# A change to a kernel

A Trainium2 kernel in raw Bass. Each change is traced through the code before it is run; then its result is given, and at the end why.

## The inputs

From the reference program:

~~~python
D_MODEL = 1024
BATCH = 1
SEQ = 256
DEPTH = 2
N_A_LAYERS = DEPTH // 2
N_B_LAYERS = DEPTH - N_A_LAYERS
SSM_EXPAND = 2
D_INNER = SSM_EXPAND * D_MODEL
SSM_HEAD_DIM = 64
SSM_HEADS = D_INNER // SSM_HEAD_DIM
SSM_GROUPS = 4
SSM_STATE = 128
CONV_WIDTH = 4
CHUNK = 256
CONV_DIM = D_INNER + 2 * SSM_GROUPS * SSM_STATE
SSM_IN_DIM = D_INNER + CONV_DIM + SSM_HEADS
MLA_HEADS = 16
QK_NOPE = 64
QK_ROPE = 32
V_HEAD = 64
Q_LORA = 384
KV_LORA = 256
ROPE_BASE = 10000.0
Q_BLOCK = 128
MLA_IN_DIM = Q_LORA + MLA_HEADS * V_HEAD
EPS = 1e-6
MIX_WIDTH = D_MODEL
ATT_WIDTH = MIX_WIDTH // 2
FOURIER_WIDTH = MIX_WIDTH - ATT_WIDTH
N_HEADS = 8
HEAD_DIM = ATT_WIDTH // (2 * N_HEADS)
V_HEAD_DIM = 2 * HEAD_DIM
N_FGROUPS = 4
FGROUP_DIM = FOURIER_WIDTH // N_FGROUPS
IN_COLS = 3 * ATT_WIDTH + FOURIER_WIDTH
D_FF = ((8 * D_MODEL + 3 * 256 - 1) // (3 * 256)) * 256
LN_EPS = 1e-5
SUBLN_EPS = 1e-5
ALPHA = (2.0 * DEPTH) ** 0.25
BETA = (8.0 * DEPTH) ** -0.25
LAMBDA_STD = 0.1
def setup_inputs(seed=0):
    out = dict(first_inputs(seed))
    for name, value in second_inputs(seed + 1).items():
        if name != "x":
            out[name + "_2"] = value
    return out
def setup_inputs(seed=0):
    import zlib
    import numpy as np
    out = dict(_drawn_inputs(seed))
    spreads = {}
    factors = {'g_pre': 4.7,
     'ssm_conv_b': 4.995,
     'ssm_g_out': 7.182,
     'kv_g_in': 8.0,
     'kv_g_latent': 8.0,
     'mla_g_q': 8.0,
     'g_final': 5.251,
     'ln_in_g_2': 5.166,
     'ln_in_b_2': 3.84,
     'lam_params_2': 2.725,
     'subln_g_2': 40.258,
     'b_f_2': 35.855,
     'ln1_g_2': 3.946,
     'ln1_b_2': 3.719,
     'ln2_g_2': 3.865,
     'ln2_b_2': 10.217}
    for name, (base, spread) in spreads.items():
        noise = np.random.default_rng([zlib.crc32(name.encode()), seed]).standard_normal(out[name].shape)
        drawn = base * np.exp(spread * noise) if base else spread * noise
        out[name] = __import__('jax').numpy.asarray(drawn.astype(out[name].dtype))
    for name, factor in factors.items():
        out[name] = (out[name] * factor).astype(out[name].dtype)
    return out
~~~

## The kernel

This version passes the check below. Parts that the changes do not touch are left out, as marked.

~~~python
import math
from contextlib import ExitStack
import numpy as np
import concourse.bass as bass
from concourse import mybir
F32 = mybir.dt.float32
F32R = mybir.dt.float32r
I32 = mybir.dt.int32
ACT = mybir.ActivationFunctionType
ALU = mybir.AluOpType
AX = mybir.AxisListType.X
P = 128
S = 256
T = S // P
# ... lines 15 to 17 left out
D_INNER, SSM_HEADS, SSM_GROUPS, SSM_STATE, SSM_HD = 2048, 32, 4, 128, 64
CONV_DIM, CONV_W = D_INNER + 2 * SSM_GROUPS * SSM_STATE, 4
HPG = SSM_HEADS // SSM_GROUPS
GW = D_INNER // SSM_GROUPS
# ... lines 22 to 34 left out
UW = 2048
RAW, SPL = 3, 4
# ... lines 37 to 50 left out
def unit_plan():
    plan = [("bc", i) for i in range(4)] + [("xs", i) for i in range(8)]
# ... lines 53 to 65 left out
    return plan
Z_SPLITS = {3: 2, 6: 3, 9: 4, 13: 5}
Z_LOWS = {4: 2, 8: 3, 11: 4, 15: 5}
# ... lines 69 to 85 stand in the diff
    GAINED["cq", _i] = ("g_pre1", 4 * _i, 4, Q_LORA)
for _i in range(4):
    GAINED["gate", _i] = ("g_pre1", 4 * (_i % 2), 4, 512)
UNITS = unit_plan()
NU = len(UNITS)
UNIT = {name: n for n, name in enumerate(UNITS)}
# ... lines 92 to 98 left out
def fourier_count(kind, g):
    return F_ORDER.index((kind, g)) + 1
def copied_count(g):
    return sum(1 for k_, _ in F_ORDER[:fourier_count("pq", g)] if k_ == "pq")
def fill_plan():
    plan = [(("x", j), "v") for j in range(4)]
    plan += [(("xs", i), "a") for i in range(8)]
    plan += [(("y", g, j), "v") for g in range(SSM_GROUPS) for j in range(2)]
# ... lines 107 to 126 left out
FILL = {name: n for n, (name, _) in enumerate(FILLS)}
# ... lines 128 to 146 left out
def build(nc, x, wstream, tables, vecs, rows, pos, wsmall, wf, params, out):
    with ExitStack() as ctx:
        def sb(name, shape, dt=F32):
            return ctx.enter_context(nc.sbuf_tensor(name, shape, dt))
        def sem(name):
            return ctx.enter_context(nc.semaphore(name))
        raw = sb("raw", [P, RAW, UW])
        whi = sb("whi", [P, SPL, UW], F32R)
        wlo = sb("wlo", [P, SPL, UW], F32R)
# ... lines 156 to 172 left out
        arena = sb("arena", [P, 13312])
        ps = ctx.enter_context(nc.psum_tensor("ps", [P, 8, 512], F32))
        G = [ps[:, i, :] for i in range(4)]
        X = [ps[:, 4 + i, :] for i in range(2)]
        TP = [ps[:, 6 + i, :] for i in range(2)]
        def bank_of(f):
            return (TP + X)[f] if f < 4 else TP[f % 2]
# ... lines 180 to 202 left out
        ncl, ex, earg = sp[2], sp[3], sp[4][:, 0:32]
# ... lines 204 to 215 left out
        zb = arena[:, 0:4096].rearrange("p (t c) -> p t c", t=T)
        xsb = arena[:, 4096:8192].rearrange("p (t c) -> p t c", t=T)
        cbm = arena[:, 8192:9728].rearrange("p (g c) -> p g c", g=SSM_GROUPS)
# ... lines 219 to 225 stand in the diff
        idr = sb("idr", [P, 32], F32R)
        idf = sb("idf", [P, P], F32R)
        later = sb("later", [P, S], F32R)
        wsm = arena[:, 4096:4608].rearrange("p (k c) -> p k c", k=KT)
        xn = arena[:, 0:2048].rearrange("p (t c) -> p t c", t=T)
        junk = arena[:, 8192:10240].rearrange("p (t c) -> p t c", t=T)
        xsf = arena[:, 1024:2048].rearrange("p (r k c) -> p r k c", r=2, k=2)
        conv = arena[:, 3072:4096].rearrange("p (r c) -> p r c", r=4)
        qb = arena[:, 0:3072].rearrange("p (t c) -> p t c", t=T)
        kb = arena[:, 3072:6144].rearrange("p (t c) -> p t c", t=T)
        vb = arena[:, 6144:8192].rearrange("p (t c) -> p t c", t=T)
        gb = arena[:, 8192:10240].rearrange("p (t c) -> p t c", t=T)
        xn1 = arena[:, 6144:8192].rearrange("p (t c) -> p t c", t=T)
        cn = arena[:, 10240:10752].rearrange("p (t c) -> p t c", t=T)
        qn = arena[:, 10752:11520].rearrange("p (t c) -> p t c", t=T)
        qkr = arena[:, 10240:11264].rearrange("p (r c) -> p r c", r=2)
        smr = arena[:, 11264:12032].rearrange("p (r c) -> p r c", r=2)
        ptr = arena[:, 12032:12800].rearrange("p (r c) -> p r c", r=2)
        rtmp = arena[:, 12800:13312]
        qkt = arena[:, 0:2048].rearrange("p (k c) -> p k c", k=8)
        v2 = arena[:, 2048:3072].rearrange("p (t c) -> p t c", t=T)
        u2 = arena[:, 3072:4096].rearrange("p (t c) -> p t c", t=T)
        cw = arena[:, 4096:5120].rearrange("p (q k) -> p q k", q=2)
        pqr = arena[:, 11776:12800].rearrange("p (r q k) -> p r q k", r=2, q=2)
        dpr = arena[:, 5120:7168].rearrange("p (r c t k) -> p r c t k", r=2, c=2, t=T)
        dar = arena[:, 7168:8192].rearrange("p (r t k) -> p r t k", r=2, t=T)
        dpt = arena[:, 8192:9216].rearrange("p (r k) -> p r k", r=2)
        dsr = arena[:, 9216:10240].rearrange("p (r t k) -> p r t k", r=2, t=T)
        od = arena[:, 10240:11264].rearrange("p (t c) -> p t c", t=T)
        osq = arena[:, 11264:11776]
        wfs = arena[:, 12800:13312]
        sgr = arena[:, 0:1024].rearrange("p (r t c) -> p r t c", r=2, t=T)
        hfr = arena[:, 1024:2048].rearrange("p (r t c) -> p r t c", r=2, t=T)
        xsum = arena[:, 2048:4096].rearrange("p (t c) -> p t c", t=T)
        ws_done, dt_t, narrow_out, krope_psum = (
            sem("ws_done"), sem("dt_t"), sem("narrow_out"), sem("krope_psum"))
        x_in = [sem(f"x_in{t}") for t in range(T)]
# ... lines 263 to 269 stand in the diff
        tp_v, tp_a = sem("tp_v"), sem("tp_a")
        dve_step, act_step, pool_step = sem("dve_step"), sem("act_step"), sem("pool_step")
        const_set = sem("const_set")
# ... lines 273 to 281 left out
        cb_psum, cb_done = sem("cb_psum"), sem("cb_done")
        clh_hi, clh_done, ex_done, bc_psum, e_done, m_done = (
            sem("clh_hi"), sem("clh_done"), sem("ex_done"), sem("bc_psum"), sem("e_done"), sem("m_done"))
        xdt_done, xe_done, int_psum, int_read = (
            sem("xdt_done"), sem("xe_done"), sem("int_psum"), sem("int_read"))
        y_head, dx_done, y_raw, z_copied, z_silu = (
            sem("y_head"), sem("dx_done"), sem("y_raw"), sem("z_copied"), sem("z_silu"))
# ... lines 289 to 315 left out
            def until(self, name, ahead=AHEAD):
                while self.n < min(UNIT[name] + 1 + ahead, NU):
                    self.one(self.n)
                    self.n += 1
        def made(eng, name):
            eng.wait_ge(w_used, UNIT[name] + 1)
# ... lines 322 to 325 left out
        def _(sp):
            def load(u, slot):
                sp.dma_start(raw[:, slot, :], wstream[bass.ds(u, 1)].rearrange("a p n -> p (a n)")
                             ).then_inc(w_loaded[slot], 16)
            for t in range(T):
                sp.dma_start(res[:, t, :], x[t * P:(t + 1) * P, :]).then_inc(x_in[t], 16)
            for u in range(RAW):
                load(u, u)
            rounds = (NU - RAW) // RAW
            with sp.Fori(0, rounds, 1) as i:
                for j in range(RAW):
                    sp.wait_ge(w_lo_v, i * RAW + (j + 1))
                    sp.wait_ge(w_lo_p, i * RAW + (j + 1))
                    load(i * RAW + (RAW + j), j)
            whole = RAW + rounds * RAW
            for u in range(whole, NU):
                sp.wait_ge(w_lo_v, u + 1 - RAW)
                sp.wait_ge(w_lo_p, u + 1 - RAW)
                load(u, u % RAW)
            last = 2 * DEPTH
            for t in range(T):
                for b in range(2):
                    sp.wait_ge(ln_done, 2 * T * last + 2 * t + b + 1)
                    c = slice(b * 512, (b + 1) * 512)
# ... lines 350 to 352 left out
        def _(pe):
            def unit_ready(name):
                u = UNIT[name]
                pe.wait_ge(w_lo_v, u + 1)
                pe.wait_ge(w_lo_p, u + 1)
                return u % SPL
            def first_half_ready(name):
                u = UNIT[name]
                pe.wait_ge(w_lo_v, u + 1)
                return u % SPL
            def rest_ready(name, end):
                if end > UW // 2:
                    pe.wait_ge(w_lo_p, UNIT[name] + 1)
            def tile_products(name, t, ah, al, kts, nks, width, banks, first, last):
                s = first_half_ready(name)
                wh = whi[:, s, 0:nks * width].rearrange("p (k c) -> p k c", k=nks)
# ... lines 369 to 371 left out
                for i, k in enumerate(kts):
# ... lines 373 to 377 left out
                    for b in range(nb):
                        c = slice(b * cw, (b + 1) * cw)
# ... lines 380 to 383 left out
                    for b in range(nb):
                        c = slice(b * cw, (b + 1) * cw)
# ... lines 386 to 388 left out
            def streamed(name, ah, al, kts, nks, width, banks, first, last):
                for t in range(T):
                    mm = tile_products(name, t, ah, al, kts, nks, width, banks[t], first, last)
                mm.then_inc(w_used, 1)
            def turned(name, ah, al, bank, when=None):
                s = first_half_ready(name)
                wh = whi[:, s, :].rearrange("p (k c) -> p k c", k=KT)
                wl = wlo[:, s, :].rearrange("p (k c) -> p k c", k=KT)
                for c in range(2):
                    o = bank[:, c * S:(c + 1) * S]
                    cc = slice(c * P, (c + 1) * P)
# ... lines 400 to 410 left out
                mm.then_inc(w_used, 1)
# ... lines 412 to 430 left out
            def keep_busy(bank, n):
                for _ in range(n):
                    pe.matmul(bank, ones[:, :], ones[:, :].unsqueeze(1).to_broadcast([P, 4, P]),
                              start=True, stop=True)
            def narrow_turn(bank, c0):
                for t in range(T):
                    tr = pe.matmul(bank[:, c0 + t * 32:c0 + (t + 1) * 32], cumt[:, t * P:(t + 1) * P],
# ... lines 438 to 444 stand in the diff
                for j in range(4):
                    bank = bank_of(FILL["x", j])
                    for k in range(2):
# ... lines 448 to 451 left out
            keep_busy(G[3], 3)
# ... lines 453 to 460 left out
            def group_products(g):
                if g < 2:
                    pe.wait_ge((cum_done, clh_done)[g], 1)
                else:
                    pe.wait_ge(cb_done, g - 1)
# ... lines 466 to 472 left out
            for i in range(12):
                if i >= 4:
                    pe.wait_ge(conv_done, 2 * (i - 3))
                name = ("bc", i) if i < 4 else ("xs", i - 4)
# ... lines 477 to 505 left out
            def z_piece(q, k):
                c, i, t = q // 4, q // 2 % 2, q % 2
                if k == 0 and i == 0:
                    if c == 0:
                        pe.wait_ge(conv_done, 2 * (9 + t))
                    elif c < 3:
# ... lines 512 to 517 stand in the diff
                wl = wlo[:, s, :].rearrange("p (k c) -> p k c", k=4)
                h_ = ahi[:, 4 * i + k, t * P:(t + 1) * P]
                l_ = alo[:, 4 * i + k, t * P:(t + 1) * P]
                pe.matmul(bank, h_, wh[:, k, :], start=(i == 0 and k == 0), stop=False,
                          skip_group_check=True)
                pe.matmul(bank, h_, wl[:, k, :], start=False, stop=False, skip_group_check=True)
                mm = pe.matmul(bank, l_, wh[:, k, :], start=False, stop=(i == 1 and k == 3),
                               skip_group_check=True)
                if t == 1 and k == 3:
                    mm.then_inc(w_used, 1)
# ... lines 528 to 546 stand in the diff
                          start=True, stop=False, skip_group_check=True)
                for j in range(2):
                    mm = pe.matmul(bank[:, j * S:(j + 1) * S],
# ... lines 550 to 567 stand in the diff
                m = mring[:, h % MR, :]
                o = slice(h % HPG * SSM_HD, (h % HPG + 1) * SSM_HD)
                xc = slice(h * SSM_HD, (h + 1) * SSM_HD)
                b0, b1 = YB[g % 2]
# ... lines 572 to 575 left out
            def y_turn(g):
                pe.wait_ge(y_raw, T * SSM_GROUPS)
# ... lines 578 to 589 left out
            for p in range(PAIRS):
                if p % 4 == INTER_AT:
                    inter(p // 4)
                if p + 2 < PAIRS:
# ... lines 594 to 603 left out
            pe.wait_ge(m_done, PAIRS)
            pe.wait_ge(int_read, SSM_GROUPS)
            y_turn(1)
            def half_products(name, t, b, ah, al, kts, bank, first, last):
                s_ = first_half_ready(name)
                c = slice(b * 512, (b + 1) * 512)
                for i, k in enumerate(kts):
                    rest_ready(name, (i + 1) * D)
                    wh = whi[:, s_, i * D:(i + 1) * D][:, c]
# ... lines 613 to 620 left out
            def acc_tail(stage, names, n0, ah_of, between):
# ... lines 622 to 624 left out
                for t, b, n in order:
# ... lines 626 to 632 left out
                    if t == 1 and b == 1:
                        mm.then_inc(w_used, 1)
                    elif n == last:
                        mm.then_inc(acc_psum, 1)
            def acc_units(stage, names, ah_of, first_wait, skew, between):
# ... lines 638 to 640 left out
                for n, (name, kts, ready) in enumerate(names[:whole]):
# ... lines 642 to 661 left out
            def banks_free():
                pe.wait_ge(y_raw, T * SSM_GROUPS)
# ... lines 664 to 679 left out
            for t in range(T):
# ... lines 681 to 686 left out
                else:
                    mm.then_inc(w_used, 1)
            narrow(X[0][0:64, 0:S], ahi, alo, 64).then_inc(ckv_psum, 1)
            cq_tile(0, 1).then_inc(w_used, 1)
            pe.wait_ge(narrow_out, 2)
            narrow_turn(X[1], 0).then_inc(krope_psum, 1)
            cq_tile(1, 1).then_inc(w_used, 1)
# ... lines 694 to 707 left out
            def part(n):
# ... lines 709 to 749 left out
                if last:
                    mm.then_inc(w_used, 1)
# ... lines 752 to 805 left out
            def o_half(q, t, b):
# ... lines 807 to 813 left out
                if (t, b) == (1, 1):
                    mm.then_inc(w_used, 1)
# ... lines 816 to 854 left out
            def lead_units(names, fills, banks, acc):
                for t in range(T):
                    pe.wait_ge(acc_read, 4 * acc + 2 * (t + 1))
                    for i, name in enumerate(names):
# ... lines 859 to 864 left out
                        if t == T - 1:
                            mm.then_inc(w_used, 1)
            for l in range(DEPTH):
# ... lines 868 to 878 left out
                v_products(0, 1).then_inc(w_used, 1)
                v_products(1, 0).then_inc(lead_t0, 1)
                v_products(1, 1).then_inc(w_used, 1)
                turned(("qk", l, 0), ahi, alo, G[0])
                turned(("qk", l, 2), ahi, alo, G[1])
                def side_piece(n):
# ... lines 885 to 908 left out
                    if done:
                        mm.then_inc(w_used, 1)
# ... lines 911 to 972 left out
                for h in range(NH + 1):
# ... lines 974 to 979 left out
                    for kind, g in fourier_steps(h):
                        fourier(kind, g)
# ... lines 982 to 987 left out
                def w_o_half(i, t, b):
# ... lines 989 to 991 left out
                    if (t, b) == (1, 1):
                        mm.then_inc(w_used, 1)
                for kind, g in fourier_steps(NH + 1):
                    fourier(kind, g)
                w_o_half(2, 0, 0)
                for kind, g in fourier_steps(NH + 2):
                    fourier(kind, g)
# ... lines 999 to 1049 left out
        def _(act):
            step = [0]
            def link(ins):
                step[0] += 1
                ins.then_inc(act_step, 1)
                act.wait_ge(act_step, step[0])
            def split_one(u):
                act.wait_ge(w_loaded[u % RAW], 16 * (u // RAW + 1))
                if u >= SPL:
                    act.wait_ge(w_used, u - SPL + 1)
                if UNITS[u] in GAINED:
                    gain, g0, n, w = GAINED[UNITS[u]]
                    for k in range(n):
                        c = slice(k * w, (k + 1) * w)
                        ins = act.activation(whi[:, u % SPL, c], raw[:, u % RAW, c], ACT.Identity,
# ... lines 1065 to 1071 stand in the diff
                n = r.stop - r.start
                if k == 2:
                    act.wait_ge(r_final, T)
# ... lines 1075 to 1094 left out
            def halves_hi(name, dst, k0, gain=None, n=2, also=None):
# ... lines 1096 to 1098 left out
                if gain is None:
                    ins = act.copy(dst[:, k0:k0 + n, :], bank[:, 0:n * S].rearrange("p (k c) -> p k c", k=n))
# ... lines 1101 to 1106 left out
            def tile_hi(name, t):
                for b in range(2):
                    f = FILL[(*name, t, b)]
                    act.wait_ge(tp_full, f + 1)
                    act.copy(ahi[:, 4 * b:4 * b + 4, t * P:(t + 1) * P],
                             TP[f % 2].rearrange("p (k c) -> p k c", k=4)).then_inc(tp_hi, 1)
# ... lines 1113 to 1115 left out
            split.until(("bc", 0), 0)
# ... lines 1117 to 1120 left out
            def dt_row_out():
                act.wait_ge(dt_t, 1)
                act.copy(cumt[:, :], X[0][0:64, 0:S]).then_inc(narrow_out, 1)
# ... lines 1124 to 1134 left out
            def last_taps(i):
                made(act, ("bc", i) if i < 4 else ("xs", i - 4))
# ... lines 1137 to 1153 left out
            def xs_out(i):
                f = FILL["xs", i]
                act.wait_ge(tp_full, f + 1)
                act.copy(xsb[:, :, i * S:(i + 1) * S], TP[f % 2].rearrange("p (t c) -> p t c", t=T)
                         ).then_inc(tp_a, 1)
            for i in range(12):
                split.until(("bc", i) if i < 4 else ("xs", i - 4))
# ... lines 1161 to 1167 left out
                if i == CUM_AT + 1:
                    act.wait_ge(cumt_psum, 1)
                    act.copy(clh[0:64, :], X[1][0:64, 0:S]).then_inc(clh_hi, 1)
# ... lines 1171 to 1178 left out
            def z_copy(c):
                made(act, ("z", 2 * c + 1))
                for t in range(T):
# ... lines 1182 to 1188 stand in the diff
                        e_ = bank[:, j * S + t * P:j * S + (t + 1) * P]
                        ins = act.activation(e_, e_, ACT.Exp, bias=ncl[:, t * 32 + h:t * 32 + h + 1])
                ins.then_inc(e_done, 1)
            act.wait_ge(cb_psum, SSM_GROUPS)
            act.activation(ex[:, 0:32], earg, ACT.Exp)
            act.activation(ex[:, 32:64], clx[:, 1, 0, :], ACT.Exp).then_inc(ex_done, 1)
# ... lines 1195 to 1200 left out
            for p in range(2, PAIRS):
# ... lines 1202 to 1239 left out
            act.wait_ge(y_raw, T * SSM_GROUPS)
# ... lines 1241 to 1252 left out
            act.copy(cumt[:, :], X[0][0:64, 0:S]).then_inc(narrow_out, 1)
# ... lines 1254 to 1264 left out
            def kv_out(hg, t, bank):
# ... lines 1266 to 1268 left out
                act.copy(kd[:, :, 0:NOPE], src[:, :, 0:NOPE])
                act.copy(vd, src[:, :, NOPE:NOPE + VH]).then_inc(kv_read, 1)
# ... lines 1271 to 1275 left out
            def uq_out(c, t, bank):
                act.copy(qb[:, t, c * 512:(c + 1) * 512], bank).then_inc(uq_read, 1)
# ... lines 1278 to 1286 left out
            def mla_qk(h):
# ... lines 1288 to 1291 left out
                act.copy(qkr[0:QKD, h % 2, :], TP[f % 2][0:QKD, :]).then_inc(tp_a, 1)
# ... lines 1293 to 1343 left out
            for l in range(DEPTH):
# ... lines 1345 to 1350 left out
                for q in range(2):
                    act.wait_ge(f_fold, 2 * l + q + 1)
                    act.copy(cw[:, q, :], X[q]).then_inc(cw_done, 1)
# ... lines 1354 to 1383 left out
                def fourier_out(kind, g):
                    act.wait_ge(f_full, 2 * NG * l + fourier_count(kind, g))
# ... lines 1386 to 1393 left out
                def diff_pt_out(h):
# ... lines 1395 to 1398 left out
                    act.copy(dpt[:, h % 2, :], TP[f % 2]).then_inc(tp_a, 1)
                probs(0)
                probs(1)
                for h in range(NH + 1):
# ... lines 1403 to 1416 left out
                    if h == 5:
                        made(act, ("vu", l, 3))
                        for t in range(T):
                            act.copy(u2[:, t, :], G[t]).then_inc(u_done, 1)
                    if h in D_SPLITS:
                        split.until((D_SPLITS[h][0], l, D_SPLITS[h][1]))
                for h in (NH + 1, NH + 2):
                    for kind, g in fourier_steps(h):
                        fourier_out(kind, g)
# ... lines 1426 to 1452 left out
        def _(dve):
            step = [0]
            def link(ins):
                step[0] += 1
                ins.then_inc(dve_step, 1)
                dve.wait_ge(dve_step, step[0])
            def split_one(u):
                dve.wait_ge(w_hi, u + 1)
                if UNITS[u] in GAINED:
                    gain, g0, n, w = GAINED[UNITS[u]]
                    for k in range(n):
                        c = slice(k * w, (k + 1) * w)
                        ins = dve.scalar_tensor_tensor(wlo[:, u % SPL, c], raw[:, u % RAW, c],
                                                       vcol(gain, g0 + k), whi[:, u % SPL, c].bitcast(F32),
                                                       ALU.mult, ALU.subtract)
                        if k * w < UW // 2 <= (k + 1) * w:
                            ins.then_inc(w_lo_v, 1)
                    ins.then_inc(w_lo_p, 1)
                    return
                c = slice(0, UW // 2)
                dve.tensor_tensor(wlo[:, u % SPL, c], raw[:, u % RAW, c],
                                  whi[:, u % SPL, c].bitcast(F32), ALU.subtract).then_inc(w_lo_v, 1)
                if u >= UNIT[WHOLE_FROM]:
                    if u == UNIT[WHOLE_FROM]:
                        dve.wait_ge(w_lo_p, u)
                    c = slice(UW // 2, UW)
                    dve.tensor_tensor(wlo[:, u % SPL, c], raw[:, u % RAW, c],
                                      whi[:, u % SPL, c].bitcast(F32), ALU.subtract).then_inc(w_lo_p, 1)
# ... lines 1481 to 1498 left out
                    dve.wait_ge(rs_done, T * n + t + 1)
                    dve.tensor_scalar(dst(t), src(t), rstd[:, 2 * n + t:2 * n + t + 1], None,
                                      ALU.mult).then_inc(xn_done, 1)
# ... lines 1502 to 1507 stand in the diff
                halves_lo(("x", j), ahi, alo, 2 * j, ("g_pre0", 2 * j))
            def trig_first():
                dve.wait_ge(pos_in, 16)
# ... lines 1511 to 1517 left out
                link(dve.tensor_scalar(turns, ang, 1.0 / (2 * math.pi), magic, ALU.mult, ALU.add))
# ... lines 1519 to 1522 left out
                link(dve.scalar_tensor_tensor(red, turns, -c1, ang, ALU.mult, ALU.add))
                link(dve.scalar_tensor_tensor(red, turns, -c2, red, ALU.mult, ALU.add))
                link(dve.scalar_tensor_tensor(red, turns, -c3, red, ALU.mult, ALU.add))
                dve.tensor_scalar(red, red, math.pi, -math.pi, ALU.min, ALU.max).then_inc(trig_pre, 1)
            def lam_first():
                lp = rowv("lam").rearrange("p (l f k) -> p l f k", l=DEPTH, f=4)
                for l in range(DEPTH):
                    for c in range(2):
                        link(dve.tensor_tensor(osq[:, 0:HD], lp[:, l, 2 * c, :], lp[:, l, 2 * c + 1, :],
                                               ALU.mult))
                        link(dve.tensor_reduce(lamv[:, 2 * l + c:2 * l + c + 1], osq[:, 0:HD], AX, ALU.add))
                dve.tensor_copy(lamv[:, 12:13], lamv[:, 0:1]).then_inc(lam_pre, 1)
            def trig_second():
                dve.wait_ge(trig_sin, 1)
                link(dve.tensor_tensor(trig[:, 4, :, :], trig[:, 3, :, :], trig[:, 3, :, :], ALU.mult))
                dve.tensor_scalar(trig[:, 4, :, :], trig[:, 4, :, :], -2.0, 1.0, ALU.mult, ALU.add
                                  ).then_inc(trig_done, 1)
                dve.wait_ge(lam_exp, 1)
                for l in range(DEPTH):
                    link(dve.tensor_scalar(lamv[:, 8 + l:9 + l], lamv[:, 5 + 2 * l:6 + 2 * l],
                                           lamv[:, 4 + 2 * l:5 + 2 * l], -lambda_init(l),
                                           ALU.subtract, ALU.add))
                    dve.tensor_scalar(vcol("subln", 2 * l, 2), vcol("subln", 2 * l, 2), 1.0 - lambda_init(l),
                                      None, ALU.mult)
            def dt_first():
                dve.wait_ge(row_in, 16)
                dve.wait_ge(dt_psum, 1)
                for t in range(T):
                    ins = dve.tensor_tensor(sp[2][:, t * 32:(t + 1) * 32], X[1][:, t * 32:(t + 1) * 32],
                                            rowv("dt_bias"), ALU.add)
# ... lines 1553 to 1556 left out
            def dt_ratio():
                dve.wait_ge(dt_exp, 1)
                link(dve.tensor_scalar(s1, e, 2.0, None, ALU.add))
# ... lines 1560 to 1563 left out
            def dt_series():
                for k in (15, 13, 11, 9):
                    link(dve.scalar_tensor_tensor(ac, ac, 1.0 / k, s2, ALU.add, ALU.mult))
            def dt_second():
                for k in (7, 5, 3):
                    link(dve.scalar_tensor_tensor(ac, ac, 1.0 / k, s2, ALU.add, ALU.mult))
                link(dve.scalar_tensor_tensor(ac, ac, 1.0, s1, ALU.add, ALU.mult))
                link(dve.scalar_tensor_tensor(dt, ac, 2.0, dt, ALU.mult, ALU.add))
# ... lines 1572 to 1577 left out
            def convolve(i):
                dve.wait_ge(tap_done, 2 * i + 2)
                for k in (2, 1, 0):
                    for n in (2 * i, 2 * i + 1):
# ... lines 1582 to 1586 left out
                        dve.scalar_tensor_tensor(acc, src, vcol("conv_w", CONV_W * ct + k), acc,
                                                 ALU.mult, ALU.add
                                                 ).then_inc(conv_step if k else conv_done, 1)
            def decay_inputs():
# ... lines 1591 to 1601 left out
                dve.tensor_copy(clh[64:P, :], ident[64:P, 0:1].to_broadcast([64, S]))
# ... lines 1603 to 1607 left out
            def group_masks(g):
                dve.wait_ge(cb_psum, g + 1)
                dve.tensor_tensor(cbm[:, g, :], X[g % 2][:, 0:384], const("mask3"), ALU.mult
                                  ).then_inc(cb_done, 1)
            for i in range(12):
                split.until(("bc", i) if i < 4 else ("xs", i - 4))
# ... lines 1614 to 1624 left out
                if i == CUM_AT + 1:
                    decay_lows()
                if i in (CB_AT, CB_AT + 1):
# ... lines 1628 to 1634 stand in the diff
                    dve.wait_ge(y_head, 2 * p + 2 - MR)
                r = 2 * p % MR
                m = mring[:, r:r + 2, :].rearrange("p j (t c) -> p j t c", t=T)
# ... lines 1638 to 1657 stand in the diff
            mixw(0)
            mixw(1)
            split.until(("z", 1))
            for p in range(PAIRS):
                if p >= 2:
                    mixw(p)
                if p % 4 == INTER_AT + 1:
# ... lines 1665 to 1669 left out
            y_out(SSM_GROUPS - 1)
            def gate_y(g):
                c = slice(g * GW, (g + 1) * GW)
                for t in range(T):
                    dve.wait_ge(z_silu, T * g + t + 1)
                    dve.wait_ge(y_raw, T * g + t + 1)
                    dve.tensor_tensor(zb[:, t, c], zb[:, t, c], xsb[:, t, c], ALU.mult
                                      ).then_inc(y_gated, 1)
            def norm_y(g):
                c = slice(g * GW, (g + 1) * GW)
# ... lines 1680 to 1707 left out
            def add_half(n, t, b, name, scale, dst):
# ... lines 1709 to 1712 left out
                c = slice(b * 512, (b + 1) * 512)
                dve.scalar_tensor_tensor(dst[:, t, c], res[:, t, c], scale, acc_bank(n, t, b), ALU.mult, ALU.add
                                         ).then_inc(acc_read, 1)
            def tile_lo(name, t):
                for b in range(2):
                    f = FILL[(*name, t, b)]
                    dve.wait_ge(tp_hi, HI_COUNT[f])
                    a = (slice(None), slice(4 * b, 4 * b + 4), slice(t * P, (t + 1) * P))
                    dve.tensor_tensor(alo[a], TP[f % 2].rearrange("p (k c) -> p k c", k=4),
# ... lines 1722 to 1739 left out
            for t in range(T):
                kc = slice(t * ROPE, (t + 1) * ROPE)
# ... lines 1742 to 1774 left out
            for t in range(T):
                kd = kb[:, t, :].rearrange("p (h w) -> p h w", w=QKD)
                kr = krope[:, t * ROPE:(t + 1) * ROPE].rearrange("p (h w) -> p h w", h=1)
                dve.tensor_copy(kd[:, :, NOPE:QKD], kr.to_broadcast([P, MH, ROPE])).then_inc(k_rope, 1)
# ... lines 1779 to 1802 left out
            def mla_pt_out(h):
# ... lines 1804 to 1807 left out
                dve.tensor_copy(ptr[:, h % 2, :], TP[f % 2][:, 0:384]).then_inc(tp_v, 1)
# ... lines 1809 to 1813 left out
            def gate_second(t):
                dve.wait_ge(gate_tanh, t + 1)
                c = gb[:, t, 512:1024]
                dve.scalar_tensor_tensor(c, c, 1.0, G[2 + t], ALU.add, ALU.mult).then_inc(gate_done, 1)
# ... lines 1818 to 1872 left out
            def stretch(n, t):
                dve.wait_ge(ln_rs, T * n + t + 1)
                for b in range(2):
                    c = slice(b * 512, (b + 1) * 512)
                    dve.scalar_tensor_tensor(res[:, t, c], xsum[:, t, c], rstd[:, 30 + t:31 + t],
                                             par[:, (n + 1) % 2, 1, c], ALU.mult, ALU.add).then_inc(ln_done, 1)
# ... lines 1879 to 1913 left out
            for l in range(DEPTH):
# ... lines 1915 to 1953 left out
                for h in range(NH + 1):
                    if h + 1 < NH:
                        scores_max(2 * h + 2)
                    for kind, g in fourier_steps(h):
                        if kind == "fy":
# ... lines 1959 to 1967 left out
                for t in range(T):
                    dve.wait_ge(do_psum, NH * (l + 1))
                    o_ = od[:, t, :].rearrange("p (h w) -> p h w", w=VD)
                    link(dve.tensor_tensor(
                        o_, G[2 + t].rearrange("p (h w) -> p h w", w=VD),
                        drc.rearrange("p (h c t) -> p h c t", c=2, t=T)[:, :, 0, t].unsqueeze(2).to_broadcast([P, NH, VD]), ALU.mult))
                    link(dve.tensor_tensor(osq, od[:, t, :], od[:, t, :], ALU.mult))
                    dve.tensor_reduce(oss[:, NH * t:NH * t + NH], osq.rearrange("p (h w) -> p h w", w=VD),
                                      AX, ALU.add).then_inc(do_ss, 1)
                for t in range(T):
                    o_ = od[:, t, :].rearrange("p (h w) -> p h w", w=VD)
                    dve.wait_ge(do_rs, T * l + t + 1)
                    dve.tensor_tensor(
                        o_, o_, ors[:, NH * t:NH * t + NH].unsqueeze(2).to_broadcast([P, NH, VD]),
# ... lines 1982 to 2044 left out
        def _(pool):
            step = [0]
            def link(ins):
                step[0] += 1
                ins.then_inc(pool_step, 1)
                pool.wait_ge(pool_step, step[0])
# ... lines 2051 to 2056 stand in the diff
                                   whi[:, u % SPL, c].bitcast(F32), ALU.subtract).then_inc(w_lo_p, 1)
            split = Splitter(pool, split_one)
            def root(n, width, tiles=range(T)):
                for t in tiles:
                    pool.wait_ge(sq_done, T * n + t + 1)
                    c = slice(2 * n + t, 2 * n + t + 1)
                    link(pool.tensor_scalar(ssq[:, c], ssq[:, c], 1.0 / width, EPS, ALU.mult, ALU.add))
                    pool.tensor_tensor(rstd[:, c], ssq[:, c], neghalf[:, 0:1], ALU.pow
                                       ).then_inc(rs_done, 1)
            def root_ln(n, tiles=range(T)):
                for t in tiles:
                    pool.wait_ge(ln_mv, T * n + t + 1)
                    c = slice(30 + t, 31 + t)
                    pool.tensor_tensor(rstd[:, c], mv[:, 2 * t + 1:2 * t + 2], neghalf[:, 0:1], ALU.pow
# ... lines 2071 to 2077 stand in the diff
                                    vcol("kv_g", 0, KT).unsqueeze(2).to_broadcast([P, KT, 32]), ALU.mult))
            wsm4 = wsm.rearrange("p k (a c) -> p k a c", a=2)
            link(pool.tensor_copy(wst4[:, :, :, 0, :], wsm4))
            pool.tensor_tensor(wst4[:, :, :, 1, :], wsm4, wst4[:, :, :, 0, :].bitcast(F32),
                               ALU.subtract).then_inc(ws_done, 1)
            def by_head(ap):
                return ap.rearrange("p (h w) -> p h w", w=SSM_HD)
            def per_head(col):
                return col.unsqueeze(2).to_broadcast([P, HPG, SSM_HD])
            def inputs_of(g):
# ... lines 2088 to 2091 left out
                if g >= 2:
                    pool.wait_ge(y_raw, T * (g - 1))
                    pool.wait_ge(int_psum, g - 1)
                c = slice(g * GW, (g + 1) * GW)
                for t in range(T):
                    pool.tensor_tensor(by_head(dxr[:, g % 2, t, :]), by_head(xsb[:, t, c]),
                                       per_head(rowv("d_skip")[:, g * HPG:(g + 1) * HPG]), ALU.mult
                                       ).then_inc(dx_done, 1)
                for t in range(T):
                    pool.wait_ge(dx_done, T * g + t + 1)
                    pool.tensor_tensor(by_head(xsb[:, t, c]), by_head(xsb[:, t, c]),
                                       per_head(dt[:, t * 32 + g * HPG:t * 32 + (g + 1) * HPG]), ALU.mult
                                       ).then_inc(xdt_done, 1)
                pool.wait_ge(xdt_done, T * g + 1)
                pool.tensor_tensor(by_head(xer[:, g % 2, :]), by_head(xsb[:, 0, c]),
                                   per_head(ex[:, g * HPG:(g + 1) * HPG]), ALU.mult).then_inc(xe_done, 1)
            for i in range(12):
                split.until(("bc", i) if i < 4 else ("xs", i - 4))
# ... lines 2110 to 2117 left out
            for g in range(SSM_GROUPS):
# ... lines 2119 to 2123 left out
            for t in range(T):
                pool.wait_ge(sq_done, T * N_F + t + 1)
                a = ssq[:, 2 * N_F + t:2 * N_F + t + 1]
                pool.tensor_scalar(a, a, LN_EPS / D, LN_EPS * EPS, ALU.mult, ALU.add).then_inc(rs_done, 1)
                root_ln(0, (t,))
            for l in range(DEPTH):
                for t in range(T):
                    pool.wait_ge(do_ss, T * l + t + 1)
                    a = oss[:, NH * t:NH * t + NH]
                    link(pool.tensor_scalar(a, a, 1.0 / VD, LN_EPS, ALU.mult, ALU.add))
# ... lines 2134 to 2138 left out
for _f, (_name, _by) in enumerate(FILLS):
# ... lines 2140 to 2167 left out
def kernel(**inputs):
# ... lines 2169 to 2177 left out
    for n, name in enumerate(UNITS):
        kind, i = name[0], name[-1]
        if kind in ("bc", "xs"):
            a = tiles(w_in, 0, 8, D_INNER + (D_INNER if kind == "bc" else 0) + 256 * i, 256)
# ... lines 2182 to 2236 left out
    for name, a in arrays.items():
        a = np.ascontiguousarray(a)
        feeds[f"in_{name}"] = a
        args.append(nc.dram_tensor(f"in_{name}", a.shape, mybir.dt.from_np(a.dtype),
                                   kind="ExternalInput").ap())
# ... lines 2242 to 2245 left out
~~~

## The check

Each version is built for the chip and then run in the instruction-level simulator with its race detector on. The run must end, and the outputs must be finite and agree with the reference within bounds. A version can fail by a data race, a semaphore race, a deadlock, NaN or inf, wrong values, a read of memory that it has not written, or a refusal by the build. The simulator fills memory that was never written with NaN and refuses most reads of bytes that still belong to an earlier tile. The race detector takes semaphore waits and drains, with what follows from them, as order. Queue order serves between TensorE's matmuls and transposes, except in the row-tile case below; on another engine it does not order a compute instruction's write after an earlier compute instruction's read, whatever the distance. It also counts as data races, when nothing orders them, two engines on one PSUM bank and 32-partition quadrant, reads included; two matmuls from different row tiles of one tiling mode into one bank and quadrant; and two Pool instructions in which different Q7 cores both read or both write the same 16 partitions, the cores being counted from each operand's start partition. A wait on an engine's compute instruction covers its earlier compute instructions. Most reads of SBUF or PSUM bytes last written under another tensor's name are refused, padding included.

## Change 1, to the kernel above

~~~diff
--- before.py
+++ after.py
@@ -69,17 +69,7 @@
 Z_COPY_AT = 8
 PAIRS = SSM_HEADS // 2
 MR = 6
-INTER_AT = 1
-def score_bank_uses():
-    uses = [("pair", 0), ("pair", 1)]
-    for p in range(PAIRS):
-        if p % 4 == INTER_AT:
-            uses += [("inter", p // 4)]
-        if p + 2 < PAIRS:
-            uses += [("pair", p + 2)]
-    return uses
-X_USES = score_bank_uses()
-X_USE = {use: n for n, use in enumerate(X_USES)}
+INTER_AT = 2
 WHOLE_FROM = ("ssm_out", 1)
 GAINED = {("ckv", 0): ("kv_g", 0, 8, KV_LORA)}
 for _i in range(2):
@@ -219,7 +209,6 @@
         bct = arena[:, 9728:11776].rearrange("p (k c) -> p k c", k=8)
         mring = arena[:, 9728:9728 + MR * S].rearrange("p (r c) -> p r c", r=MR)
         xer = arena[:, 11264:12288].rearrange("p (r c) -> p r c", r=2)
-        yin = arena[:, 12288:12800]
         dxr = par[:, 1].rearrange("p r (t c) -> p r t c", t=T)
         cumt = sb("cumt", [64, S])
         clh = sb("clh", [P, S], F32R)
@@ -263,7 +252,7 @@
         ident_in, tab_in, vec_in, wf_in = sem("ident_in"), sem("tab_in"), sem("vec_in"), sem("wf_in")
         row_in, pos_in, wsm_in = sem("row_in"), sem("pos_in"), sem("wsm_in")
         w_loaded = [sem(f"w_loaded{i}") for i in range(RAW)]
-        w_hi, w_lo_v, w_lo_p, w_used = sem("w_hi"), sem("w_lo_v"), sem("w_lo_p"), sem("w_used")
+        first_rest, w_hi, w_lo_v, w_lo_p, w_used = sem("first_rest"), sem("w_hi"), sem("w_lo_v"), sem("w_lo_p"), sem("w_used")
         par_in = [sem("par_in0"), sem("par_in1")]
         tp_full = sem("tp_full")
         tp_hi = sem("tp_hi")
@@ -438,7 +427,7 @@
                                    const("ident2")[0:64, :], start=True, stop=True, skip_group_check=True)
                 return tr
             pe.wait_ge(const_set, 1)
-            keep_busy(G[3], 7)
+            keep_busy(G[3], 5)
             pe.wait_ge(ident_in, 16)
             for t in range(T):
                 pe.wait_ge(xn_done, t + 1)
@@ -512,6 +501,7 @@
                         pe.wait_ge(z_copied, T * (c - 1) + t + 1)
                     else:
                         pe.wait_ge(y_raw, T * 2 + t + 1)
+                        pe.wait_ge(int_read, SSM_GROUPS)
                 bank = G[t] if c < 3 else G[2 + t]
                 s = unit_ready(("z", 2 * c + i))
                 wh = whi[:, s, :].rearrange("p (k c) -> p k c", k=4)
@@ -528,19 +518,14 @@
             def z_half(q):
                 for k in range(4):
                     z_piece(q, k)
-            def score_bank(use):
-                n = X_USE[use]
-                if n < 2:
-                    pe.wait_ge(cb_done, 3 + n)
+            def score_bank(p):
+                if p < 2:
+                    pe.wait_ge(cb_done, 3 + p)
                 else:
-                    kind, i = X_USES[n - 2]
-                    if kind == "pair":
-                        pe.wait_ge(m_done, i + 1)
-                    else:
-                        pe.wait_ge(int_read, i + 1)
-                return X[n % 2]
+                    pe.wait_ge(m_done, p - 1)
+                return X[p % 2]
             def cum_rows(p):
-                bank = score_bank(("pair", p))
+                bank = score_bank(p)
                 if p == 0:
                     pe.wait_ge(clh_done, 1)
                 pe.matmul(bank, idf[:, :], later[:, :].unsqueeze(1).to_broadcast([P, 2, S]),
@@ -550,18 +535,21 @@
                                    idr[:, 2 * p + j:2 * p + j + 1].to_broadcast([P, P]), clh[:, :],
                                    start=False, stop=True, skip_group_check=True)
                 mm.then_inc(bc_psum, 1)
+            YB = [[G[2], G[3]], [TP[0], TP[1]]]
             def inter(g):
-                bank = score_bank(("inter", g))
+                if g >= 1:
+                    pe.wait_ge(y_raw, T * g)
                 pe.wait_ge(xe_done, g + 1)
-                pe.matmul(bank, cbm[:, g, P:S], xer[:, g % 2, :], start=True, stop=True
+                pe.matmul(YB[(g + 1) % 2][0], cbm[:, g, P:S], xer[:, g % 2, :], start=True, stop=True
                           ).then_inc(int_psum, 1)
-            YB = [[G[2], G[3]], [TP[0], TP[1]]]
             def scan_head(h):
                 g = h // HPG
                 if h % HPG == 0:
                     pe.wait_ge(xdt_done, T * (g + 1))
                     if g == 0:
                         pe.wait_ge(conv_done, 24)
+                    if g >= 1:
+                        pe.wait_ge(int_read, g)
                     if g >= 2:
                         pe.wait_ge(y_raw, T * (g - 1))
                 pe.wait_ge(m_done, h // 2 + 1)
@@ -1065,7 +1053,8 @@
                                              scale=vcol(gain, g0 + k))
                     ins.then_inc(w_hi, 1)
                 else:
-                    act.copy(whi[:, u % SPL, :], raw[:, u % RAW, :]).then_inc(w_hi, 1)
+                    c = slice(0, UW // 2 if u == 0 else UW)
+                    act.copy(whi[:, u % SPL, c], raw[:, u % RAW, c]).then_inc(w_hi, 1)
             split = Splitter(act, split_one)
             def load_par(k):
                 r = (slice(0, 1), slice(1, 3), slice(3, 5), slice(5, 7), slice(7, 9), slice(9, 11))[k]
@@ -1182,7 +1171,7 @@
                     act.copy(zb[:, t, c * GW:(c + 1) * GW], G[t]).then_inc(z_copied, 1)
             def decays(p):
                 act.wait_ge(bc_psum, p + 1)
-                bank = X[X_USE["pair", p] % 2]
+                bank = X[p % 2]
                 for j in range(2):
                     h = 2 * p + j
                     for t in range(T):
@@ -1502,6 +1491,8 @@
             dve.memset(ones[:, :], 1.0)
             dve.memset(neghalf[:, :], -0.5).then_inc(const_set, 1)
             scale_rows(N_X, lambda t: xn[:, t, :], lambda t: res[:, t, :])
+            dve.wait_ge(w_loaded[0], 16)
+            dve.tensor_copy(whi[:, 0, UW // 2:UW], raw[:, 0, UW // 2:UW]).then_inc(first_rest, 1)
             split.until(("bc", 0), 0)
             dve.wait_ge(vec_in, 16)
             for j in range(4):
@@ -1628,7 +1619,7 @@
                     group_masks(2 * (i - CB_AT))
                     group_masks(2 * (i - CB_AT) + 1)
             def pair_bank(p):
-                return X[X_USE["pair", p] % 2].rearrange("p (j t c) -> p j t c", j=2, t=T)
+                return X[p % 2].rearrange("p (j t c) -> p j t c", j=2, t=T)
             def mixw(p):
                 dve.wait_ge(e_done, p + 1)
                 if p >= MR // 2:
@@ -1638,20 +1629,20 @@
                 c = cbm[:, p // 4, :].rearrange("p (b c) -> p b c", b=3)[:, 0:3:2, :]
                 dve.tensor_tensor(m, pair_bank(p), c.unsqueeze(1).to_broadcast([P, 2, T, P]), ALU.mult
                                   ).then_inc(m_done, 1)
+            YB = ((G[2], G[3]), (TP[0], TP[1]))
             def carry(g):
                 dve.wait_ge(ex_done, 1)
                 dve.wait_ge(int_psum, g + 1)
-                bank = X[X_USE["inter", g] % 2]
-                dve.tensor_tensor(yin.rearrange("p (h w) -> p h w", w=SSM_HD),
-                                  bank.rearrange("p (h w) -> p h w", w=SSM_HD),
-                                  ex[:, 32 + g * HPG:32 + (g + 1) * HPG].unsqueeze(2).to_broadcast(
-                                      [P, HPG, SSM_HD]), ALU.mult).then_inc(int_read, 1)
+                bank = YB[(g + 1) % 2][0]
+                b_ = bank.rearrange("p (h w) -> p h w", w=SSM_HD)
+                link(dve.tensor_tensor(b_, b_, ex[:, 32 + g * HPG:32 + (g + 1) * HPG].unsqueeze(2).to_broadcast(
+                    [P, HPG, SSM_HD]), ALU.mult))
+                dve.wait_ge(dx_done, T * (g + 1))
+                dve.tensor_tensor(dxr[:, g % 2, 1, :], bank, dxr[:, g % 2, 1, :], ALU.add).then_inc(int_read, 1)
                 dve.wait_ge(int_read, g + 1)
-                dve.wait_ge(dx_done, T * (g + 1))
-                link(dve.tensor_tensor(dxr[:, g % 2, 1, :], dxr[:, g % 2, 1, :], yin, ALU.add))
             def y_out(g):
                 dve.wait_ge(y_head, (g + 1) * HPG)
-                b = ((G[2], G[3]), (TP[0], TP[1]))[g % 2]
+                b = YB[g % 2]
                 for t in range(T):
                     dve.tensor_tensor(xsb[:, t, g * GW:(g + 1) * GW], b[t], dxr[:, g % 2, t, :], ALU.add
                                       ).then_inc(y_raw, 1)
@@ -2051,6 +2042,8 @@
             def split_one(u):
                 if u >= UNIT[WHOLE_FROM]:
                     return
+                if u == 0:
+                    pool.wait_ge(first_rest, 1)
                 pool.wait_ge(w_hi, u + 1)
                 c = slice(UW // 2, UW)
                 pool.tensor_tensor(wlo[:, u % SPL, c], raw[:, u % RAW, c],
@@ -2071,7 +2064,7 @@
                                        ).then_inc(ln_rs, 1)
             pool.wait_ge(const_set, 1)
             root(N_X, D)
-            split.until(("bc", 0), 0)
+            split.until(("bc", 0), 1)
             pool.wait_ge(wsm_in, 16)
             pool.wait_ge(vec_in, 16)
             link(pool.tensor_tensor(wsm[:, :, 32:64], wsm[:, :, 32:64],
~~~

### Trace

1. Hunks in order.
- Constants: `INTER_AT` goes 1 to 2; `X_USES` and `X_USE` go.
- `yin` (arena 12288:12800) goes.
- New semaphore `first_rest`.
- `keep_busy(G[3], 5)` replaces 7.
- `z_piece`, c=3, gains a wait on `int_read` 4.
- `score_bank(p)` uses X[p%2] and waits on `cb_done` or `m_done`.
- `inter(g)` writes `YB[(g + 1) % 2][0]`; `scan_head` gains a wait on `int_read` g.
- ACT copies only the first half of unit 0; DVE copies the second half of `whi` slot 0.
- `decays` and `pair_bank` use X[p%2].
- `carry` scales the PSUM bank in place, then adds it into `dxr`.
- Pool waits on `first_rest` at u=0 and splits two units before `wsm`.

2. Unit 0, who writes what. ACT writes whi[0, 0:1024] and raises `w_hi` to 1. DVE waits `w_loaded[0]` 16, writes whi[0, 1024:2048], raises `first_rest`. Pool waits both before reading whi's second half and raw. The destination is F32R and the source F32 in SBUF, the pattern `pool.tensor_copy(wst4...)` also uses. The residual is raw minus the stored value, so any rounding difference between ACT and DVE is compensated.

3. Can PE read the DVE half too early? `first_half_ready` waits only on `w_lo_v` ≥ 1, and part of `turned` is left out. That increment comes from a DVE compute instruction after the copy on the same engine, and a wait on an engine's compute instruction covers its earlier compute instructions. Even a reader that takes only `w_lo_v` is ordered after the copy.

4. Reuse of slot 0. SP reloads raw slot 0 after `w_lo_v` ≥ 1 and `w_lo_p` ≥ 1; both follow the DVE copy. ACT writes unit 4 into whi slot 0 after `w_used` ≥ 1, after the products. `w_loaded[0]` cannot pass 16 before the DVE wait, since its next load needs `w_lo_v`. Ordered throughout.

5. Pool's `split.until(("bc", 0), 1)`: n runs 0, 1, so Pool needs `w_hi` ≥ 2 before it makes `ws_done`. Does ACT need `ws_done` before splitting unit 1? ACT's printed path is unit 0, four left-out lines, definitions, then the i=0 call with default AHEAD. Unit 1 needs only `w_loaded[1]`, no `w_used`. `dt_row_out` waits on a narrow PE result and would close a cycle only if called before that loop; its call is left out. `root(N_X, D)` still runs before the Pool split, so `xn_done` and the x transposes do not hang on it. DVE's copy follows `scale_rows` and waits only on the load. No printed cycle.

6. Score banks by hand. p=0: `cb_done` 3, mask g=2 has read X[0]. p=1: `cb_done` 4, g=3 has read X[1]. p=2: `m_done` 1, mixw(0) has read X[0]. p=9: `m_done` 8, mixw(7) has read X[1]. p=15: `m_done` 14, mixw(13). ACT and DVE take the same X[p%2]. The ACT in-place exponent precedes mixw through `e_done`. The inter product no longer takes an X bank, so no alternation is disturbed.

7. Inter banks. g=0: TP[0] at p=2. g=1: G[2] at p=6. g=2: TP[0] at p=10. g=3: G[2] at p=14. Group g itself writes YB[g%2], the other pair, so its sums are not overwritten by the inter product. For g=1, G[2] holds group 0's y: `y_raw` ≥ 2 means y_out(0) has read both banks. For g=3, `y_raw` ≥ 6 covers y_out(2). The old contents are free.

8. g=0 has no bank wait: is TP[0] still read by ACT? Its last use before is fill 10, ("xs", 6), read by `xs_out`. inter(0) waits `xe_done` 1, and PE has already waited `m_done` 2 for heads 2 and 3. `m_done` follows `e_done` from ACT `decays`, and a wait on ACT's instruction covers ACT's earlier copies, so these waits reach that `xs_out` only if it stands before those `decays`. The `decays` calls for p=0 and 1, and the last `xs_out` calls, stand in left-out lines; the printed ACT order puts the 12-trip loop before `decays`. The printed lines leave this order open.

9. Next group after inter. h=8 (p=4) writes TP[0] after `int_read` 1; carry(0) has finished reading and writing the bank. h=16 (p=8) waits `int_read` 2 for G[2]; h=24 waits 3. After inter(3), z c=3 writes G[2] and now waits `int_read` 4. y_turn(1), into TP, follows the explicit `int_read` 4 wait. The bank × quadrant guard which the Trainium skill's PSUM page asks for is kept by semaphores.

10. Deadlock over carry. DVE reaches carry(0) at p=3 after mixw(3), which needs cum_rows(3), issued at PE p=1; inter(0) at PE p=2 precedes h=8. Middle: inter(1) at PE p=6 waits y_out(0). PE has by then issued cum_rows(7), so DVE can go through mixw(7). y_out(0) needs `y_head` 8, from PE p=3. It must stand before carry(1) at DVE p=7. Its exact call is left out; group 2's inputs also need it before p=8. Last: inter(3) at p=14 waits y_out(2), whose heads end at p=11. mixw(15) needs `y_head` 26, heads issued by p=12, and cum_rows(15) from p=13. No printed line forms a cycle.

11. Does z c=3 wait on an inter not yet issued? It would if q=12 came before p=14 on PE. The z calls are left out. c=3 waits `y_raw` 5, which needs group 2's heads, issued by p=11, so this points to a place late in or after the loop. That likely leaves inter(3) ahead of it.

12. `carry` operands: first op reads the PSUM bank and SBUF `ex`, second reads the PSUM bank and SBUF `dxr`; one PSUM input each, F32 writes. `link` orders the two. `dx_done` T*(g+1) covers Pool's write of dxr slot g%2, and the trailing `int_read` wait orders y_out's read. Pool refills dxr for g+2 after `y_raw` T*(g+1), and xer after `int_psum` g+1. The value is y-bank + D·x + inter·ex, the same sum as before. PE bits: later groups meet set bits as they did after transposes or earlier groups, so a first start still governs.

13. `yin` has no remaining printed reader; `ptr` and `wfs` over that area are separate views of the same tensor and their phase is unchanged. The keep_busy count changes only filler.

14. Weighing: the printed waits cover the new accesses except inter(0) into TP[0], whose order the printed lines leave open. The riskiest is inter(0) into TP[0]; next is the placement of y_out before carry, partly unseen. The forecast is that the version passes, with a hang or PSUM race as the remaining risk.

Verdict before the run: it passes the check (chance of passing: 82 in 100).

### Result

The version passed the check. It also gave the right result on a Trainium2 chip.

## Why change 1 passed

A near version failed with a data race:

~~~text
PsumBankConflict: PSUM bank conflict (core 0): PE WRITE(ps) and the earlier DVE READ(ps) both use PSUM bank 2, partitions 0-31, and nothing orders them: the earlier instruction is DVE instruction #172 and engine PE is only synchronized with DVE instructions through #170.
Prior Instruction I-7914 : DVE TensorTensor wait:S[dx_done]>=8 out=[dt.float32@par_set+3584:[[4096, 128], [1, 512]]] in=[dt.float32@ps_set+1024:[[4096, 128], [1, 512]], dt.float32@par_set+3584:[[4096, 128], [1, 512]]] op=AluOpType.add  update:S[int_read]++1
[cut]
~~~

From that version to this one:

~~~diff
--- before.py
+++ after.py
@@ -502,4 +502,5 @@
                     else:
                         pe.wait_ge(y_raw, T * 2 + t + 1)
+                        pe.wait_ge(int_read, SSM_GROUPS)
                 bank = G[t] if c < 3 else G[2 + t]
                 s = unit_ready(("z", 2 * c + i))
~~~

The change moves the inter product from an X bank into the first bank of the other y pair. For g=3, `YB[(g + 1) % 2][0]` is `G[2]`, PSUM bank 2. `carry(3)` scales that bank in place, then adds it into `dxr` and raises `int_read` to 4. The next PE user is `z_piece` with c=3, t=0, whose bank is `G[2 + t]`.

Its older wait, `pe.wait_ge(y_raw, T * 2 + t + 1)`, asks for 5 at t=0. That covers only the first `y_out(2)` instruction, and says nothing of `carry(3)`. The added `pe.wait_ge(int_read, SSM_GROUPS)` asks for 4, which only the fourth carry's add can supply.

The near version lacks just that line. Its message names the DVE add with `wait:S[dx_done]>=8` (T*(3+1)), input `ps_set+1024` (2 × 512, bank 2) and `update:S[int_read]++1`. PE was synchronized only through #170, and this is #172. The PE writer is not named; it is likely the first z matmul of c=3.

The deciding rule is in the message and the PSUM page alike: two engines on one bank and quadrant need an order, reads included. The page reports a hardware error and mostly wrong data for overlapping accesses; the near version on a chip is not run.

The trace in hindsight. Step 9 decided it: "z c=3 writes G[2] and now waits `int_read` 4". One detail of step 13 is false: `wfs` is arena 12800:13312 and only begins where `yin` (12288:12800) ended. The printed views that do overlap it are `ptr` (12032:12800) and `pqr` (11776:12800). The slip does not touch the verdict, since the change only removes `yin`. Step 14 ranked inter(0) into TP[0] as riskiest, while the near version's failure lies at z c=3; step 9 had already closed that place. Steps 5, 8, 10 and 11 rested partly on left-out calls: `dt_row_out`, the first decays, `y_out` before carry, and the z calls. The pass shows no hang or race from these placements in the simulator. The near message also bears on step 11: the carry with `dx_done` 8 preceded the PE write, as step 11 inferred for inter(3).

To carry over. When a product moves into a PSUM bank that another phase later reuses, find that bank's next writer and check that it waits on the moved product's last reader, since its older wait may cover only the former reader.
